# A change to a kernel

A Trainium2 kernel in raw Bass for eight cores. Each change is traced through the code before it is run; then its result is given, and at the end why.

## The inputs

From the reference program:

~~~python
D_MODEL = 1024
BATCH = 8
SEQ = 2048
DEPTH = 1
DEC_BATCH = 128
DEC_SEQ = 4
PAST_LEN = 16384
PAGE_SIZE = 128
D_CONV = D_MODEL
CONV_W = 31
D_POOL = D_MODEL
POOL_WINDOWS = (2, 4, 8, 16)
N_POOL_GROUPS = len(POOL_WINDOWS)
POOL_GROUP = D_POOL // N_POOL_GROUPS
MAX_POOL = max(POOL_WINDOWS)
D_FF = 4 * D_MODEL
N_MOD = 6
D_IN = 2 * D_CONV + D_POOL + 2 * D_MODEL
EPS = 1e-6
kernel_name = "conv_pool_gated_hybrid_step"
def setup_inputs(seed: int = 0) -> dict:
    key = jax.random.key(seed)
    ks = jax.random.split(key, 24)
    f32 = jnp.float32
    nrm = lambda k, shape, s: jax.random.normal(k, shape, f32) * s
    return {
        "x_prompt": nrm(ks[0], (BATCH, SEQ, D_MODEL), 1.0),
        "x_sample": nrm(ks[1], (DEC_BATCH, DEC_SEQ, D_MODEL), 1.0),
        "state_conv": nrm(ks[2], (DEPTH, DEC_BATCH, CONV_W - 1, D_CONV), 1.0),
        "state_pool": nrm(ks[3], (DEPTH, DEC_BATCH, MAX_POOL - 1, D_POOL), 1.0),
        "c_prompt": nrm(ks[4], (BATCH, D_MODEL), 1.0),
        "c_sample": nrm(ks[5], (DEC_BATCH, D_MODEL), 1.0),
        "w_ada": nrm(ks[6], (DEPTH, D_MODEL, N_MOD * D_MODEL), 0.5 * D_MODEL ** -0.5),
        "b_ada": nrm(ks[7], (DEPTH, N_MOD * D_MODEL), 0.01),
        "w_in": nrm(ks[8], (DEPTH, D_MODEL, D_IN), D_MODEL ** -0.5),
        "conv_w": nrm(ks[9], (DEPTH, CONV_W, D_CONV), CONV_W ** -0.5),
        "conv_b": nrm(ks[10], (DEPTH, D_CONV), 0.01),
        "ln_g": 1.0 + nrm(ks[11], (DEPTH, D_CONV), 0.05),
        "ln_b": nrm(ks[12], (DEPTH, D_CONV), 0.01),
        "w_conv_out": nrm(ks[13], (DEPTH, D_CONV, D_MODEL), D_CONV ** -0.5),
        "pool_mix": nrm(ks[14], (DEPTH, N_POOL_GROUPS, POOL_GROUP, POOL_GROUP), POOL_GROUP ** -0.5),
        "pool_scale": 1.0 + nrm(ks[15], (DEPTH, D_POOL), 0.05),
        "w_pool_out": nrm(ks[16], (DEPTH, D_POOL, D_MODEL), D_POOL ** -0.5),
        "w_out": nrm(ks[17], (DEPTH, D_MODEL, D_MODEL), D_MODEL ** -0.5),
        "w_ff1": nrm(ks[18], (DEPTH, D_MODEL, D_FF), D_MODEL ** -0.5),
        "w_ff2": nrm(ks[19], (DEPTH, D_FF, D_MODEL), D_FF ** -0.5),
        "final_g": 1.0 + nrm(ks[20], (D_MODEL,), 0.05),
    }
~~~

## The kernel

This version passes the check below. Parts that the changes do not touch are left out, as marked.

~~~python
import itertools
import numpy as np
from contextlib import ExitStack
import concourse.bass as bass
import concourse.mybir as mybir
from concourse.bass_utils import run_bass_kernel_spmd
F32 = mybir.dt.float32
BF16 = mybir.dt.bfloat16
AF = mybir.ActivationFunctionType
ALU = mybir.AluOpType
D = 1024
NCH = 8
SEQ = 2048
NT = 512
NTILES = SEQ // NT
NS = 16
LS = 4
NW = NS * LS
HC = 30
HP = 15
# ... lines 21 to 26 left out
SH1, SC1, G1, SH2, SC2, G2 = range(6)
CONV_B, LN_G, LN_B, FG = range(4)
# ... lines 29 to 37 left out
class Buf:
    __slots__ = ("name", "last_w", "readers")
    def __init__(self, name):
        self.name = name
        self.last_w = None
        self.readers = []
class Ins:
    __slots__ = ("eng", "fn", "deps", "sig", "cnt", "dma_key", "dma_val", "is_dma", "idx")
class Sched:
# ... lines 47 to 51 left out
    def op(self, eng, fn, reads=(), writes=(), dma_key=None, out_dma=False):
        ins = Ins()
        ins.eng = eng
        ins.fn = fn
        ins.sig = False
        ins.cnt = 0
        ins.is_dma = dma_key is not None
        ins.dma_key = dma_key
        ins.dma_val = 0
        ins.idx = len(self.q[eng])
        if ins.is_dma:
            v = self.dma_cnt.get(dma_key, 0) + 16
            self.dma_cnt[dma_key] = v
            ins.dma_val = v
        deps = {}
        for b in reads:
            if b.last_w is not None:
                deps[id(b.last_w)] = (b.last_w, True)
        for b in writes:
            if b.last_w is not None and id(b.last_w) not in deps:
                deps[id(b.last_w)] = (b.last_w, False)
            for r in b.readers:
                if id(r) not in deps:
                    deps[id(r)] = (r, False)
        final = []
        for d, raw in deps.values():
            if (not d.is_dma) and (not ins.is_dma) and d.eng == eng:
                if eng == "pe":
                    continue
                if not STRICT_SAME_ENGINE:
                    if not raw or ins.idx - d.idx >= SAFE_DIST:
                        continue
            final.append(d)
        ins.deps = final
        for b in reads:
            b.readers.append(ins)
        for b in writes:
            b.last_w = ins
            b.readers = []
        self.q[eng].append(ins)
        if out_dma:
            self.all_dma_out.append(ins)
        return ins
    def emit(self, stack):
# ... lines 96 to 114 left out
        for e in ENGS:
            n = (nsig[e] + EPOCH - 1) // EPOCH
            esems[e] = [stack.enter_context(nc.semaphore(f"s_{e}_{i}")) for i in range(max(n, 1))]
        dsems = {}
        for k in self.dma_cnt:
            dsems[k] = stack.enter_context(nc.semaphore("d_" + "_".join(str(x) for x in k)))
# ... lines 121 to 153 left out
def build_nc():
# ... lines 155 to 163 left out
    sconv = din("sconv", [NS, HC, D])
    spool = din("spool", [NS, HP, D])
# ... lines 166 to 176 left out
    ncs_old = dout("ncs_old", [NS, HC - LS, D])
    nps_old = dout("nps_old", [NS, HP - LS, D])
    ncs_new = dout("ncs_new", [128, NCH * NW])
    nps_new = dout("nps_new", [128, NCH * NW])
    with ExitStack() as st:
        S = Sched(nc)
        def sb(name, shape, dt=F32):
            return st.enter_context(nc.sbuf_tensor(name, list(shape), dt))
        def bufs(name, n):
            return [Buf(f"{name}{i}") for i in range(n)]
# ... lines 187 to 191 left out
        AW = HC + NT
        aext = sb("aext", [128, NCH, AW], BF16); aB = bufs("a", NCH)
        cf = sb("cf", [128, NCH, NT]); cfB = bufs("cf", NCH)
        pooled = sb("pooled", [128, NCH, NT], BF16); plB = bufs("pl", NCH)
        r2f = sb("r2f", [128, 32 * 512 + 256], BF16)
        sg32 = r2f[:].bitcast(F32)
        UW = NT + HP
        cuts = sorted({256 * i for i in range(33)} | {4096 + UW * i for i in range(9)} | {32 * 256 + 128})
        cutB = [(cuts[i], cuts[i + 1], Buf(f"sg{i}")) for i in range(len(cuts) - 1)]
        def segs(lo, hi):
            return [b for a, z, b in cutB if a < hi and z > lo]
        sgB = [segs(512 * i, 512 * (i + 1)) for i in range(17)]
        r2B = [segs(256 * i, 256 * (i + 1)) for i in range(32)]
        s_t = sb("s_t", [128, NCH, NT], BF16); sB = bufs("s", NCH)
        RINGS = {"q": (4, NT), "p": (4, NT + 16), "n": (3, NT)}
        tmps = {r: [(sb(f"t{r}{i}", [128, w]), Buf(f"t{r}{i}")) for i in range(n)] for r, (n, w) in RINGS.items()}
        accN = sb("accN", [128, NT]); accNB = Buf("accN")
        acc1 = sb("acc1", [128, NT]); acc1B = Buf("acc1")
# ... lines 210 to 216 stand in the diff
        scT = sb("scT", [128, NCH, NS + 1], BF16); scB = Buf("scT")
        cw = sb("cw_sb", [128, NCH, CW]); cwB = Buf("cw")
        vecs = sb("vecs", [128, 4, NCH]); vecB = Buf("vecs")
        psc = sb("psc_sb", [128, NCH]); pscB = Buf("psc")
        bT = sb("bT_sb", [128, 48]); bTB = Buf("bT")
        ident = sb("ident", [128, 128]); identB = Buf("ident")
        identb = sb("identb", [128, 128], BF16); identbB = Buf("identb")
        ones = sb("ones", [128, 128]); onesB = Buf("ones")
        oned = sb("oned", [128, 128]); onedB = Buf("oned")
        epst = sb("epst", [128, 1]); epsB = Buf("eps")
        invc = sb("invc", [128, 4, 16]); invB = Buf("invc")
        utail = sb("utail", [128, NCH, HP]); utB = bufs("ut", NCH)
        NSTAT = 6
        stat = [sb(f"stat{i}", [128, 4, 4]) for i in range(NSTAT)]; statB = bufs("stat", NSTAT)
        xs = sb("xs", [128, NCH, NW]); xsB = Buf("xs")
        hs = sb("hs", [128, NCH, NW], BF16); hsB = Buf("hs")
        cfs = sb("cfs", [128, NCH, NW]); cfsB = Buf("cfs")
        pls = sb("pls", [128, NCH, NW], BF16); plsB = Buf("pls")
# ... lines 235 to 255 left out
        def conv_banks(join):
            for i in CVB:
                assert i not in held and (i in lru) != join
                if join:
                    lru.append(i)
                else:
                    lru.remove(i)
        def get_ps(hold=False):
            i = next(b for b in lru if b not in held)
            lru.remove(i)
            lru.append(i)
            if hold:
                held.add(i)
            return psum[i], psB[i]
        def unhold(psb):
            i = psB.index(psb)
            held.discard(i)
            lru.remove(i)
            lru.append(i)
        def get_tmp(r):
            i = rr[r]; rr[r] = (i + 1) % RINGS[r][0]
            return tmps[r][i]
        def get_stat():
            i = rr["stat"]; rr["stat"] = (i + 1) % NSTAT
            return stat[i], statB[i]
        dg_live = set()
# ... lines 282 to 350 left out
        def mm(ps, pB, c0, c1, pairs):
            n = len(pairs)
            for i, (l, lB, r, rB) in enumerate(pairs):
                S.op("pe", lambda e, l=l, r=r, i=i: e.matmul(ps[:, c0:c1], lhsT=l, rhs=r, start=(i == 0), stop=(i == n - 1)),
                     reads=lB + rB, writes=[pB])
        def wcol(slot, k, c, ncols=512):
            return slot[:, k * ncols + c * 128:k * ncols + (c + 1) * 128]
# ... lines 358 to 365 left out
        for hf in range(2):
# ... lines 367 to 411 left out
        def sq_add(state, ap, b):
            if state["n"] == 0:
                state["n"] = 1
                state["first"] = (accN[:, :], accNB)
                S.op("act", lambda e: e.activation(out=accN[:, :], in_=ap, func=AF.Square), reads=[b], writes=[accNB])
                return
            t_, tB_ = get_tmp("q")
            S.op("act", lambda e: e.activation(out=t_[:, 0:NT], in_=ap, func=AF.Square), reads=[b], writes=[tB_])
            acc_add(state, accN, accNB, t_[:, 0:NT], tB_)
        def new_state():
            return {"n": 0, "first": None}
        def make_diag(rst, rB, np_=128, nq=4):
            d, dB = get_dgb()
            S.op("dve", lambda e: e.tensor_tensor(
                out=d[0:np_, 0:nq, 0:np_], in0=ident[0:np_, 0:np_].unsqueeze(1).to_broadcast([np_, nq, np_]),
                in1=rst.unsqueeze(2).to_broadcast([np_, nq, np_]), op=ALU.mult),
                reads=[identB, rB], writes=[dB])
            return d, dB
        def mean_bc(acc, aBuf):
            ps, pB = get_ps(hold=True)
            S.op("pe", lambda e: e.matmul(ps[:, 0:NT], lhsT=oned[:, :], rhs=acc[:, :], start=True, stop=True),
# ... lines 433 to 441 stand in the diff
            return ps, pB
        def mod_half(v, b):
            slot, slB, _ = use_block(("ada", ADA0 + 2 * v + b))
            ps, pB = get_ps()
            for cc in range(4):
                mm(ps, pB, cc * 17, (cc + 1) * 17, [(wcol(slot, k, cc), [slB], scT[:, k, :], [scB]) for k in range(NCH)])
            c0 = v * 8 + b * 4
            S.op("dve", lambda e: e.tensor_tensor(
                out=modT[:, c0:c0 + 4, :], in0=ps[:, 0:68].rearrange("p (c n) -> p c n", n=17),
                in1=bT[:, c0:c0 + 4].unsqueeze(2).to_broadcast([128, 4, 17]), op=ALU.add),
                reads=[pB, bTB], writes=[modB[v]])
            if v == G1:
                S.op("dve", lambda e: e.tensor_scalar(out=modT[:, c0:c0 + 4, :], in0=modT[:, c0:c0 + 4, :],
                                                      scalar1=0.5, scalar2=None, op0=ALU.mult), reads=[modB[v]], writes=[modB[v]])
            if v in (SC1, SC2):
                S.op("dve", lambda e: e.tensor_scalar(out=modT[:, c0:c0 + 4, :], in0=modT[:, c0:c0 + 4, :],
                                                      scalar1=1.0, scalar2=None, op0=ALU.add), reads=[modB[v]], writes=[modB[v]])
        def mcol(v, c):
            return modT[:, v * 8 + c, 0:1]
# ... lines 461 to 466 left out
        def s_rms():
# ... lines 468 to 475 left out
            st_, stB = get_stat()
# ... lines 477 to 486 left out
        def s_norm(dst, dstB, vsc, vsh):
            d, dB = yield from s_rms()
# ... lines 489 to 496 left out
        def s_pool():
# ... lines 498 to 520 left out
        def s_ln():
# ... lines 522 to 531 left out
            st_, stB = ln_small(ps, pB, NW, 1, 1)
# ... lines 533 to 540 left out
            S.op("dve", lambda e: e.tensor_tensor(out=cfs[:], in0=cfs[:], in1=vecs[:, LN_G, :].unsqueeze(2).to_broadcast([128, NCH, NW]),
                                                  op=ALU.mult), reads=[cfsB, vecB], writes=[cfsB])
            S.op("dve", lambda e: e.tensor_tensor(out=cfs[:], in0=cfs[:], in1=vecs[:, LN_B, :].unsqueeze(2).to_broadcast([128, NCH, NW]),
                                                  op=ALU.add), reads=[cfsB, vecB], writes=[cfsB])
            S.op("act", lambda e: e.activation(out=ss[:], in_=cfs[:], func=AF.Silu), reads=[cfsB], writes=[ssB])
        def s_resid(ps, pB, v):
            t_, tB_ = get_tmp("n")
            tv = t_[:, 0:NT].rearrange("p (c n) -> p c n", n=NW)
            S.op("dve", lambda e: e.tensor_tensor(out=v4(tv), in0=v4(psv(ps)), in1=mseq(v), op=ALU.mult), reads=[pB, modB[v]], writes=[tB_])
            S.op("dve", lambda e: e.tensor_tensor(out=xs[:], in0=xs[:], in1=tv, op=ALU.add), reads=[xsB, tB_], writes=[xsB])
        def load_x(t):
            for hf in range(2):
                S.op("sp", lambda e, hf=hf: e.dma_start(out=xT[t % 2][:, hf * 2048:(hf + 1) * 2048],
                                                        in_=xin[t][:, hf * 2048:(hf + 1) * 2048]),
                     writes=xTB[t % 2][4 * hf:4 * hf + 4] + (aesB if t == 1 else []), dma_key=("x", t % 2, hf))
        def norm1(t):
            b = t % 2
            sn = new_state()
            for j in range(NCH):
# ... lines 560 to 566 stand in the diff
                S.op("dve", lambda e, j=j, t_=t_: e.tensor_tensor(out=t_[:, 0:NT], in0=xch(b, j), in1=ps[:, 0:NT], op=ALU.mult),
                     reads=[xTB[b][j], pB], writes=[tB_])
                S.op("act", lambda e, j=j, t_=t_: e.activation(out=h[:, j, :], in_=t_[:, 0:NT], func=AF.Identity,
                                                               bias=mcol(SH1, j), scale=mcol(SC1, j)),
                     reads=[tB_, modB[SH1], modB[SC1]], writes=[hB[j]])
                if j in (1, 3, 5):
                    yield
# ... lines 574 to 580 stand in the diff
                S.op("dve", lambda e, j=j, t_=t_: e.tensor_tensor(out=t_[:, 0:NT], in0=xch(b, j), in1=ps[:, 0:NT], op=ALU.mult),
                     reads=[xTB[b][j], pB], writes=[tB_])
# ... lines 583 to 589 stand in the diff
            b = t % 2
            S.op("sp", lambda e: e.dma_start(out=yo[t][:, j0 * NT:j1 * NT], in_=xT[b][:, j0 * NT:j1 * NT]),
# ... lines 592 to 598 stand in the diff
                    S.op("dve", lambda e, j=j: e.scalar_tensor_tensor(out=xch(b, j), in0=xch(b, j), scalar=vecs[:, FG, j:j + 1],
                                                                      in1=ps[:, 0:NT], op0=ALU.mult, op1=ALU.mult),
                         reads=[xTB[b][j], vecB, pB], writes=[xTB[b][j]])
                    y_out(t, j, j + 1)
                unhold(pB)
                return
            for j in range(NCH):
                S.op("dve", lambda e, j=j: e.scalar_tensor_tensor(out=xch(b, j), in0=xch(b, j), scalar=vecs[:, FG, j:j + 1],
                                                                  in1=ps[:, 0:NT], op0=ALU.mult, op1=ALU.mult),
                     reads=[xTB[b][j], vecB, pB], writes=[xTB[b][j]])
                if j % 2 == 1:
                    y_out(t, j - 1, j + 1)
                    if j < 7:
                        yield
            unhold(pB)
        dgroups = []
        for t_ in range(NTILES):
# ... lines 616 to 636 left out
        def conv_taps_pe(t, j, ps, pB, ntap, sample=None):
# ... lines 638 to 652 left out
        def conv_evict(j, ps, pB, s1, s2):
            S.op("act", lambda e: e.activation(out=cf[:, j, :], in_=ps[:, 0:NT], func=AF.Identity,
                                               bias=vecs[:, CONV_B, j:j + 1], scale=1.0),
# ... lines 656 to 708 left out
        def ln_small(ps, pB, np_, nq, o2):
            st_, stB = get_stat()
# ... lines 711 to 713 left out
            S.op("act", lambda e: e.activation(out=st_[0:np_, 1, 0:nq], in_=st_[0:np_, 0, 0:nq], func=AF.Sqrt, bias=epst[0:np_, 0:1], scale=1.0),
                 reads=[stB, epsB], writes=[stB])
            S.op("dve", lambda e: e.reciprocal(out=st_[0:np_, 2, 0:nq], in_=st_[0:np_, 1, 0:nq]), reads=[stB], writes=[stB])
            S.op("dve", lambda e: e.scalar_tensor_tensor(out=st_[0:np_, 3, 0:nq], in0=ps[0:np_, 0:nq], scalar=-1.0, in1=st_[0:np_, 2, 0:nq],
                                                         op0=ALU.mult, op1=ALU.mult), reads=[pB, stB], writes=[stB])
            return st_, stB
        def ln(t):
            p1, p1B = mean_bc(acc1, acc1B)
            p2, p2B = mean_bc(acc2, acc2B)
            q_, qB_ = get_tmp("q")
            S.op("act", lambda e: e.activation(out=q_[:, 0:NT], in_=p1[:, 0:NT], func=AF.Square), reads=[p1B], writes=[qB_])
            S.op("dve", lambda e: e.tensor_tensor(out=p2[:, 0:NT], in0=p2[:, 0:NT], in1=q_[:, 0:NT], op=ALU.subtract),
                 reads=[p2B, qB_], writes=[p2B])
            yield
            rstd(p2, p2B, bcs[:], bcsB)
            unhold(p2B)
            yield
            for j in range(NCH):
# ... lines 732 to 738 stand in the diff
                     reads=[tB_, vecB], writes=[sB[j]] + (uxsB if t == 0 else []))
                if j < NCH - 1:
                    yield
            unhold(p1B)
        conv_state = {}
        def stage_A(t, hook):
            smp = t == 0
            bg["a"] = 0
            last = t == NTILES - 1
            for b in range(4):
                slot, slB, _ = use_block(("w", B_A + b))
                if smp:
                    sp_, spB = get_ps(hold=True)
                for jj in range(2):
                    j = 2 * b + jj
                    pg, pgB = get_ps()
                    mm(pg, pgB, 0, NT, [(wcol(slot, k, 2 * jj + 1), [slB], h[:, k, :], [hB[k]]) for k in range(NCH)])
# ... lines 756 to 770 left out
                    if smp and jj == 1:
                        unhold(spB)
                        j0 = 2 * b
                        t_, tB_ = get_tmp("n")
                        S.op("act", lambda e, sp_=sp_, t_=t_: e.activation(out=t_[:, 0:128], in_=sp_[:, 128:256], func=AF.Sigmoid),
                             reads=[spB], writes=[tB_])
                        S.op("dve", lambda e, sp_=sp_, t_=t_, j0=j0: e.tensor_tensor(
                            out=a32[:, j0 * NW:(j0 + 2) * NW], in0=sp_[:, 0:128], in1=t_[:, 0:128], op=ALU.mult),
                            reads=[spB, tB_], writes=[a32B])
                        S.op("dve", lambda e, j0=j0: e.tensor_copy(
                            out=aes[:, j0:j0 + 2, :, HC:HC + LS], in_=a32[:, j0 * NW:(j0 + 2) * NW].rearrange("p (c n t) -> p c n t", c=2, t=LS)),
                            reads=[a32B], writes=[aesB[b]])
                    bg["a"] = j + 1
                    if j == 1 and not smp:
                        bg["gen"] = conv_gen(t, new_state(), new_state())
                        bg["rate"] = 0.5
                        bg["credit"] = 0.0
                    if j >= 1:
# ... lines 789 to 794 stand in the diff
        def ue_bufs(i):
            return segs(4096 + i * UW, 4096 + (i + 1) * UW)
        PFIN = {3: 0, 6: 1, 8: 2, 10: 3, 12: 4, 13: 5, 14: 6, 15: 7}
        def pool_chain(j, g, w, ue, ueB, first):
            prev, pvB = ue, ueB
            d = 1
            two = []
            while d < w:
                lo = 2 * d - 1
                if len(two) < 2:
                    two.append(get_tmp("p"))
                nx, nxB = two[0] if (d in (1, 4)) else two[1]
                S.op("pool", lambda e, prev=prev, nx=nx, lo=lo, d=d: e.tensor_tensor(
                    out=nx[:, lo:UW], in0=prev[:, lo:UW], in1=prev[:, lo - d:UW - d], op=ALU.add), reads=pvB, writes=[nxB])
                prev, pvB = nx, [nxB]
                d *= 2
            yield
# ... lines 812 to 829 left out
        def stage_U(t, hook):
            chains = []
# ... lines 832 to 837 left out
            for i, j in enumerate(UORD):
                if i % 4 == 0:
                    slot, slB, _ = use_block(("w", B_U + i // 4))
# ... lines 841 to 874 left out
        def stage_G(t, gi, hook, chains=None):
            smp = t == 0
            bg["rate"] = 0.8
            base = B_GA if gi == 0 else B_GB
            if smp:
                sp_, spB = get_ps(hold=True)
            for j in range(NCH):
                if j % 4 == 0:
                    slot, slB, _ = use_block(("w", base + j // 4))
                pq, pqB = get_ps()
                mm(pq, pqB, 0, NT, [(wcol(slot, k, j % 4), [slB], h[:, k, :], [hB[k]]) for k in range(NCH)])
                ci = gi * 8 + j
                S.op("act", lambda e, ci=ci, pq=pq: e.activation(out=sg32[:, ci * 512:(ci + 1) * 512], in_=pq[:, 0:NT], func=AF.Tanh, scale=0.5),
                     reads=[pqB], writes=sgB[ci])
                if smp:
                    mm(sp_, spB, j * NW, (j + 1) * NW, [(wcol(slot, k, j % 4), [slB], hs[:, k, :], [hsB]) for k in range(NCH)])
                if chains is not None:
                    pool_turn(chains, 8 + j)
                pump(1.73)
                hook(j)
            if smp:
                unhold(spB)
                S.op("act", lambda e: e.activation(out=sgs[:, gi, :], in_=sp_[:, 0:512], func=AF.Tanh, scale=0.5), reads=[spB], writes=[sgsB[gi]])
# ... lines 898 to 919 left out
        def stage_PO(t, hook):
            smp = t == 0
            if smp:
                sp_, spB = get_ps(hold=True)
            for j in range(NCH):
                if j % 4 == 0:
                    if smp:
                        slot, slL, bmerged = merged[j // 4]
                    else:
                        slot, slB, _ = use_block(("w", B_PO + j // 4))
                        slL = [slB]
                pb_, pbB = get_ps()
                mm(pb_, pbB, 0, NT, [(wcol(slot, k, j % 4), slL, pooled[:, k, :], [plB[k]]) for k in range(NCH)])
                sgb = sg32[:, (8 + j) * 512:(9 + j) * 512]
                S.op("dve", lambda e, pb_=pb_, sgb=sgb: e.scalar_tensor_tensor(out=sgb, in0=sgb, scalar=1.0, in1=pb_[:, 0:NT], op0=ALU.add, op1=ALU.mult),
                     reads=[pbB] + sgB[8 + j], writes=sgB[8 + j])
                if smp:
                    mm(sp_, spB, j * NW, (j + 1) * NW, [(wcol(slot, k, j % 4), slL, pls[:, k, :], [plsB]) for k in range(NCH)])
                    if j % 4 == 3:
                        release(bmerged)
                hook(j)
            if smp:
                unhold(spB)
                S.op("dve", lambda e: e.scalar_tensor_tensor(out=sgs[:, 1, :], in0=sgs[:, 1, :], scalar=1.0, in1=sp_[:, 0:512], op0=ALU.add, op1=ALU.mult),
                     reads=[spB, sgsB[1]], writes=[sgsB[1]])
        def stage_CO(t, hook):
            smp = t == 0
            if smp:
                sp_, spB = get_ps(hold=True)
            for j in range(NCH):
                if j % 4 == 0:
                    slot, slB, _ = use_block(("w", B_CO + j // 4))
                pa_, paB = get_ps()
                mm(pa_, paB, 0, NT, [(wcol(slot, k, j % 4), [slB], s_t[:, k, :], [sB[k]]) for k in range(NCH)])
                sga = sg32[:, j * 512:(j + 1) * 512]
                S.op("dve", lambda e, pa_=pa_, sga=sga: e.scalar_tensor_tensor(out=sga, in0=sga, scalar=1.0, in1=pa_[:, 0:NT], op0=ALU.add, op1=ALU.mult),
                     reads=[paB] + sgB[j], writes=sgB[j])
                S.op("pool" if j < 6 else "dve", lambda e, j=j, sga=sga: e.tensor_tensor(out=pooled[:, j, :], in0=sga, in1=sg32[:, (8 + j) * 512:(9 + j) * 512],
                                                                    op=ALU.add), reads=sgB[j] + sgB[8 + j], writes=[plB[j]])
                if smp:
                    mm(sp_, spB, j * NW, (j + 1) * NW, [(wcol(slot, k, j % 4), [slB], ss[:, k, :], [ssB]) for k in range(NCH)])
                hook(j)
            if smp:
                unhold(spB)
                S.op("dve", lambda e: e.scalar_tensor_tensor(out=sgs[:, 0, :], in0=sgs[:, 0, :], scalar=1.0, in1=sp_[:, 0:512], op0=ALU.add, op1=ALU.mult),
                     reads=[spB, sgsB[0]], writes=[sgsB[0]])
                S.op("dve", lambda e: e.tensor_tensor(out=pls[:].rearrange("p c n -> p (c n)"), in0=sgs[:, 0, :], in1=sgs[:, 1, :], op=ALU.add),
                     reads=sgsB, writes=[plsB])
        def stage_O(t, hook):
# ... lines 969 to 973 left out
            for j in range(NCH):
                if j % 4 == 0:
                    slot, slB, _ = use_block(("w", B_O + j // 4))
# ... lines 977 to 988 left out
        def stage_F(t, smp):
            b = t % 2
            bg["rate"] = 0.97
            for jb in range(8):
                slot, slB, _ = use_block(("w", B_F1 + jb))
                if smp and jb % 2 == 0:
                    sp_, spB = get_ps(hold=True)
                for jj in range(4):
                    j = jb * 4 + jj
                    pf, pfB = get_ps()
# ... lines 999 to 1018 left out
            for j in range(NCH):
                slot, slB, _ = use_block(("w", B_F2 + j))
                pw, pwB = get_ps()
                for q in range(4):
                    for k in range(q * 8, q * 8 + 8):
                        S.op("pe", lambda e, k=k, pw=pw, slot=slot: e.matmul(
                            pw[:, 0:NT], lhsT=slot[:, k * 128:(k + 1) * 128], rhs=r2f[:, k * 512:(k + 1) * 512], start=(k == 0), stop=(k == 31)),
                            reads=[slB] + r2B[k], writes=[pwB])
                    pump(1.73)
                S.op("dve", lambda e, j=j, pw=pw: e.scalar_tensor_tensor(out=xch(b, j), in0=pw[:, 0:NT], scalar=mcol(G2, j), in1=xch(b, j),
                                                                         op0=ALU.mult, op1=ALU.add),
                     reads=[pwB, modB[G2], xTB[b][j]], writes=[xTB[b][j]])
                sq_add(sn, xch(b, j), xTB[b][j])
                if smp:
                    mm(sp_, spB, j * NW, (j + 1) * NW,
                       [(slot[:, k * 128:(k + 1) * 128], [slB], r2s[:, k * NW:(k + 1) * NW], [r2sB[k // 8]]) for k in range(32)])
            if smp:
                unhold(spB)
                s_resid(sp_, spB, G2)
        def last_end(t):
            b = t % 2
# ... lines 1040 to 1046 stand in the diff
                return xT[b][:, j * NT + c0:j * NT + c1]
            def sq(first, j, c0, c1, rB, wB):
                if first:
                    S.op("act", lambda e: e.activation(out=accN[:, c0:c1], in_=xv(j, c0, c1), func=AF.Square), reads=rB, writes=wB)
                    return
                t_, tB_ = get_tmp("q")
                S.op("act", lambda e: e.activation(out=t_[:, 0:c1 - c0], in_=xv(j, c0, c1), func=AF.Square), reads=rB, writes=[tB_])
                S.op("pool", lambda e: e.tensor_tensor(out=accN[:, c0:c1], in0=accN[:, c0:c1], in1=t_[:, 0:c1 - c0], op=ALU.add),
                     reads=[tB_] + wB, writes=wB)
            def resid(j, ps, pB, v, c0, c1, rB, wB):
# ... lines 1057 to 1123 stand in the diff
                c0 = hf * H
                for j in range(NCH):
                    slot, slB, _ = o_blk[j // 4]
                    ps, pB = get_ps()
                    mm(ps, pB, 0, H, [(wcol(slot, k, j % 4), [slB], pooled[:, k, c0:c0 + H], [plB[k]]) for k in range(NCH)])
                    resid(j, ps, pB, G1, c0, c0 + H, [xTB[b][j]], [xB[hf][j]])
                    if j < NCH - 1:
# ... lines 1131 to 1156 stand in the diff
                slot, slB, _ = use_block(("w", B_F1 + jb))
                for jj in range(4):
                    j = jb * 4 + jj
                    f1_group(slot, slB, j, 0, NT, [[sB[k], sHB[k]] for k in range(NCH)], r2B[j] + [rHB[j]])
            def f2_group(slot, slB, c0, c1, rd, hook):
                pw, pwB = get_ps()
                n = c1 - c0
                for k in range(32):
                    S.op("pe", lambda e, k=k: e.matmul(pw[:, 0:n], lhsT=slot[:, k * 128:(k + 1) * 128], rhs=r2f[:, k * 512 + c0:k * 512 + c1],
                                                       start=(k == 0), stop=(k == 31)), reads=[slB] + rd(k), writes=[pwB])
                    hook(k)
                return pw, pwB
            both = lambda k: r2B[k] + [rHB[k]]
            for j in range(6):
                slot, slB, _ = use_block(("w", B_F2 + j))
                pw, pwB = f2_group(slot, slB, 0, NT, both, nohook)
# ... lines 1173 to 1192 left out
        def s_final():
            d, dB = yield from s_rms()
# ... lines 1195 to 1201 left out
        def hooks(*acts):
            table = {}
            for j, fn in acts:
                table.setdefault(j, []).append(fn)
            def hook(j):
                for fn in table.get(j, ()):
                    fn()
            return hook
        def step(g):
            return lambda: next(g, None)
# ... lines 1212 to 1252 left out
        def late_loads():
            load_sh(2)
            load_sh(3)
            S.op("sp", lambda e: e.dma_start(out=uxs[:, 0:UTOT], in_=uhist), reads=[aB[3]], writes=sB + uxsB, dma_key=("c", 7))
        def pm_scale():
            for g in range(4):
                for eh in range(2):
                    S.op("act", lambda e, g=g, eh=eh: e.activation(
                        out=pmS[:, g, eh, :], in_=pmF[:, (g * 2 + eh) * 256:(g * 2 + eh + 1) * 256], func=AF.Copy,
                        scale=psc[:, 2 * g + eh:2 * g + eh + 1]), reads=plB + [pscB], writes=pmSB)
        def cv(*js):
            def go():
                for j in js:
                    conv0(j)
            return go
        def md(v, b):
            return lambda: mod_half(v, b)
        stage_A(0, hooks((3, late_loads), (3, cv(0)), (5, md(G1, 0)), (5, cv(1, 2)), (7, md(G1, 1)), (7, pm_scale), (7, cv(3))))
# ... lines 1271 to 1290 stand in the diff
            stage_A(t, hooks(*acts))
            stage_F(t - 1, t == 1)
            n3 = norm3(t - 1)
            acts = []
            if t == 1:
# ... lines 1296 to 1313 stand in the diff
                stage_O(t, hooks((1, step(n1)), (3, step(n1)), (5, step(n1))))
        assert blk["n"] == len(plan), (blk["n"], len(plan))
        S.emit(st)
    return nc
_NC_CACHE = {}
def kernel(x_prompt, x_sample, state_conv, state_pool, c_prompt, c_sample, w_ada, b_ada, w_in,
           conv_w, conv_b, ln_g, ln_b, w_conv_out, pool_mix, pool_scale, w_pool_out, w_out,
# ... lines 1321 to 1398 left out
~~~

## The check

Each version is built for the chip and then run in the instruction-level simulator with its race detector on. The run must end, and the outputs must be finite and agree with the reference within bounds. A version can fail by a data race, a semaphore race, a deadlock, NaN or inf, wrong values, a read of memory that it has not written, or a refusal by the build. The simulator fills memory that was never written with NaN and refuses most reads of bytes that still belong to an earlier tile. The race detector takes semaphore waits and drains, with what follows from them, as order. Queue order serves between TensorE's matmuls and transposes, except in the row-tile case below; on another engine it does not order a compute instruction's write after an earlier compute instruction's read, whatever the distance. It also counts as data races, when nothing orders them, two engines on one PSUM bank and 32-partition quadrant, reads included; two matmuls from different row tiles of one tiling mode into one bank and quadrant; and two Pool instructions in which different Q7 cores both read or both write the same 16 partitions, the cores being counted from each operand's start partition. A wait on an engine's compute instruction covers its earlier compute instructions. Most reads of SBUF or PSUM bytes last written under another tensor's name are refused, padding included.

## Change 1, to the kernel above

~~~diff
--- before.py
+++ after.py
@@ -210,7 +210,7 @@
         acc2 = sb("acc2", [128, NT]); acc2B = Buf("acc2")
         bcs = sb("bcs", [128, NT]); bcsB = Buf("bcs")
         NDGB = 2
-        dgb = [sb(f"dgb{i}", [128, 1, 128]) for i in range(NDGB)]; dgbB = bufs("dgb", NDGB)
+        dgb = [sb(f"dgb{i}", [128, 2, 128]) for i in range(NDGB)]; dgbB = bufs("dgb", NDGB)
         NDG = 2
         dgp = [sb(f"dgp{i}", [128, T_PE, 128], BF16) for i in range(NDG)]; dgpB = [bufs(f"dgp{i}_", T_PE) for i in range(NDG)]
         modT = sb("modT", [128, 48, NS + 1]); modB = bufs("mod", 6)
@@ -433,9 +433,9 @@
                  reads=[onedB, aBuf], writes=[pB])
             return ps, pB
         def rstd(ps, pB, out, oB):
-            S.op("act", lambda e: e.activation(out=ps[:, 0:NT], in_=ps[:, 0:NT], func=AF.Sqrt, bias=epst[:, 0:1], scale=1.0),
+            S.op("act", lambda e: e.activation(out=ps[:, 0:NT], in_=ps[:, 0:NT], func=AF.Ln, bias=epst[:, 0:1], scale=1.0),
                  reads=[pB, epsB], writes=[pB])
-            S.op("dve", lambda e: e.reciprocal(out=out, in_=ps[:, 0:NT]), reads=[pB], writes=[oB])
+            S.op("act", lambda e: e.activation(out=out, in_=ps[:, 0:NT], func=AF.Exp, scale=-0.5), reads=[pB], writes=[oB])
         def rms_bc():
             ps, pB = mean_bc(accN, accNB)
             rstd(ps, pB, ps[:, 0:NT], pB)
@@ -560,7 +560,9 @@
                 sq_add(sn, xch(b, j), xTB[b][j])
                 if j % 2 == 1:
                     yield
-            ps, pB = rms_bc()
+            ps, pB = mean_bc(accN, accNB)
+            yield
+            rstd(ps, pB, ps[:, 0:NT], pB)
             yield
             for j in range(NCH):
                 t_, tB_ = get_tmp("n")
@@ -574,7 +576,9 @@
             unhold(pB)
         def norm2(t):
             b = t % 2
-            ps, pB = rms_bc()
+            ps, pB = mean_bc(accN, accNB)
+            yield
+            rstd(ps, pB, ps[:, 0:NT], pB)
             yield
             for j in range(NCH):
                 t_, tB_ = get_tmp("n")
@@ -583,7 +587,7 @@
                 S.op("act", lambda e, j=j, t_=t_: e.activation(out=s_t[:, j, :], in_=t_[:, 0:NT], func=AF.Identity,
                                                                bias=mcol(SH2, j), scale=mcol(SC2, j)),
                      reads=[tB_, modB[SH2], modB[SC2]], writes=[sB[j]])
-                if j in (1, 3, 5):
+                if j == 3:
                     yield
             unhold(pB)
         def y_out(t, j0, j1):
@@ -592,7 +596,9 @@
                  reads=xTB[b][j0:j1], dma_key=("y", b, j0), out_dma=True)
         def norm3(t):
             b = t % 2
-            ps, pB = rms_bc()
+            ps, pB = mean_bc(accN, accNB)
+            yield
+            rstd(ps, pB, ps[:, 0:NT], pB)
             yield
             if t == NTILES - 1:
                 for j in range(NCH):
@@ -732,7 +738,7 @@
                 t_, tB_ = get_tmp("n")
                 S.op("dve", lambda e, j=j, t_=t_: e.tensor_tensor(out=t_[:, 0:NT], in0=cf[:, j, :], in1=p1[:, 0:NT], op=ALU.subtract),
                      reads=[cfB[j], p1B], writes=[tB_])
-                S.op("dve" if t > 0 and j % 2 else "pool", lambda e, t_=t_: e.tensor_tensor(out=t_[:, 0:NT], in0=t_[:, 0:NT], in1=bcs[:], op=ALU.mult),
+                S.op("pool", lambda e, t_=t_: e.tensor_tensor(out=t_[:, 0:NT], in0=t_[:, 0:NT], in1=bcs[:], op=ALU.mult),
                      reads=[tB_, bcsB], writes=[tB_])
                 S.op("act", lambda e, j=j, t_=t_: e.activation(out=s_t[:, j, :], in_=t_[:, 0:NT], func=AF.Silu,
                                                                bias=vecs[:, LN_B, j:j + 1], scale=vecs[:, LN_G, j:j + 1]),
@@ -789,6 +795,8 @@
                         pump(3.46)
                     hook(j)
             if last:
+                S.op("sp", lambda e: e.dma_start(out=ncs_old, in_=sconv[:, LS:HC, :]), dma_key=("o", 5), out_dma=True)
+                S.op("sp", lambda e: e.dma_start(out=nps_old, in_=spool[:, LS:HP, :]), dma_key=("o", 6), out_dma=True)
                 S.op("sp", lambda e: e.dma_start(out=ncpo, in_=a32[:, 0:NCH * HC]), reads=[a32B], dma_key=("o", 0), out_dma=True)
             if smp:
                 S.op("sp", lambda e: e.dma_start(out=ncs_new, in_=a32[:, :]), reads=[a32B], dma_key=("o", 1), out_dma=True)
@@ -1040,7 +1048,6 @@
             H = NT // 2
             xHB, sHB, rHB = bufs("xh", NCH), bufs("sh", NCH), bufs("rh", 32)
             accH = (accNB, Buf("accNh"))
-            rsH = (bcsB, Buf("bcsh"))
             xB = (xTB[b], xHB)
             s_B = (sB, sHB)
             def xv(j, c0, c1):
@@ -1057,67 +1064,62 @@
                 S.op("dve", lambda e: e.scalar_tensor_tensor(out=xv(j, c0, c1), in0=ps[:, 0:c1 - c0], scalar=mcol(v, j), in1=xv(j, c0, c1),
                                                              op0=ALU.mult, op1=ALU.add), reads=[pB, modB[v]] + rB, writes=wB)
             xtra = [None, None]
-            def stats(hf):
-                ps, pB = get_ps(True)
-                c0 = hf * H
-                t_, tB_ = xtra[hf]
-                S.op("pe", lambda e: e.matmul(ps[:, 0:H], lhsT=oned[:, :], rhs=accN[:, c0:c0 + H], start=True, stop=False),
-                     reads=[onedB, accH[hf]], writes=[pB])
-                S.op("pe", lambda e: e.matmul(ps[:, 0:H], lhsT=oned[:, :], rhs=t_[:, 0:H], start=False, stop=True),
-                     reads=[onedB, tB_], writes=[pB])
-                S.op("act", lambda e: e.activation(out=ps[:, 0:H], in_=ps[:, 0:H], func=AF.Sqrt, bias=epst[:, 0:1], scale=1.0),
-                     reads=[pB, epsB], writes=[pB])
-                S.op("dve", lambda e: e.reciprocal(out=bcs[:, c0:c0 + H], in_=ps[:, 0:H]), reads=[pB], writes=[rsH[hf]])
-                unhold(pB)
             def sq_last(j, hf):
                 c0 = hf * H
                 t_, tB_ = get_tmp("q")
                 S.op("act", lambda e: e.activation(out=t_[:, 0:H], in_=xv(j, c0, c0 + H), func=AF.Square), reads=[xB[hf][j]], writes=[tB_])
                 xtra[hf] = (t_, tB_)
             def n2(hf):
-                stats(hf)
+                ps, pB = get_ps(True)
+                c0 = hf * H
+                x_, xB_ = xtra[hf]
+                S.op("pe", lambda e: e.matmul(ps[:, 0:H], lhsT=oned[:, :], rhs=accN[:, c0:c0 + H], start=True, stop=False),
+                     reads=[onedB, accH[hf]], writes=[pB])
+                S.op("pe", lambda e: e.matmul(ps[:, 0:H], lhsT=oned[:, :], rhs=x_[:, 0:H], start=False, stop=True),
+                     reads=[onedB, xB_], writes=[pB])
+                S.op("act", lambda e: e.activation(out=ps[:, 0:H], in_=ps[:, 0:H], func=AF.Ln, bias=epst[:, 0:1], scale=1.0),
+                     reads=[pB, epsB], writes=[pB])
+                S.op("act", lambda e: e.activation(out=ps[:, 0:H], in_=ps[:, 0:H], func=AF.Exp, scale=-0.5), reads=[pB], writes=[pB])
                 yield
-                c0 = hf * H
                 for j in range(NCH):
-                    if j == 4:
-                        yield
                     t_, tB_ = get_tmp("n")
-                    S.op("dve", lambda e, j=j, t_=t_: e.tensor_tensor(out=t_[:, 0:H], in0=xv(j, c0, c0 + H), in1=bcs[:, c0:c0 + H], op=ALU.mult),
-                         reads=[xB[hf][j], rsH[hf]], writes=[tB_])
-                    if j % 3 == 2:
-                        S.op("pool", lambda e, j=j, t_=t_: e.tensor_scalar(out=s_t[:, j, c0:c0 + H], in0=t_[:, 0:H], scalar1=mcol(SC2, j),
-                                                                           scalar2=mcol(SH2, j), op0=ALU.mult, op1=ALU.add),
-                             reads=[tB_, modB[SH2], modB[SC2]], writes=[s_B[hf][j]])
-                        continue
+                    S.op("dve", lambda e, j=j, t_=t_: e.tensor_tensor(out=t_[:, 0:H], in0=xv(j, c0, c0 + H), in1=ps[:, 0:H], op=ALU.mult),
+                         reads=[xB[hf][j], pB], writes=[tB_])
                     S.op("act", lambda e, j=j, t_=t_: e.activation(out=s_t[:, j, c0:c0 + H], in_=t_[:, 0:H], func=AF.Identity,
                                                                    bias=mcol(SH2, j), scale=mcol(SC2, j)),
                          reads=[tB_, modB[SH2], modB[SC2]], writes=[s_B[hf][j]])
-            ON_POOL = (1, 4, 6)
+                    if j in (1, 3, 5):
+                        yield
+                unhold(pB)
             def n3(hf):
-                stats(hf)
+                ps, pB = get_ps()
+                c0 = hf * H
+                x_, xB_ = xtra[hf]
+                for q in range(2):
+                    S.op("pe", lambda e, q=q: e.matmul(ps[:, q:q + 1], lhsT=accN[:, c0 + q * 128:c0 + (q + 1) * 128], rhs=oned[:, 0:1],
+                                                       start=True, stop=False), reads=[accH[hf], onedB], writes=[pB])
+                    S.op("pe", lambda e, q=q: e.matmul(ps[:, q:q + 1], lhsT=x_[:, q * 128:(q + 1) * 128], rhs=oned[:, 0:1],
+                                                       start=False, stop=True), reads=[xB_, onedB], writes=[pB])
+                st_, stB = get_stat()
+                S.op("act", lambda e: e.activation(out=st_[:, 0, 0:2], in_=ps[:, 0:2], func=AF.Sqrt, bias=epst[:, 0:1], scale=1.0),
+                     reads=[pB, epsB], writes=[stB])
+                S.op("dve", lambda e: e.reciprocal(out=st_[:, 1, 0:2], in_=st_[:, 0, 0:2]), reads=[stB], writes=[stB])
+                d, dB = make_diag(st_[:, 1, 0:2], stB, 128, 2)
                 yield
-                c0 = hf * H
-                pre = {}
-                if hf == 1:
-                    for j in ON_POOL:
-                        t_, tB_ = get_tmp("n")
-                        pre[j] = (t_, tB_)
-                        S.op("act", lambda e, j=j, t_=t_: e.activation(out=t_[:, 0:H], in_=xv(j, c0, c0 + H), func=AF.Copy, scale=vecs[:, FG, j:j + 1]),
-                             reads=[xB[hf][j], vecB], writes=[tB_])
+                dg_live.discard(dgbB.index(dB))
+                pb, pbB = get_ps(True)
+                S.op("pe", lambda e: e.matmul(pb[:, 0:H], lhsT=ones[:, :], rhs=d[:, 0:2, :].rearrange("p q n -> p (q n)"), start=True, stop=True),
+                     reads=[onesB, dB], writes=[pbB])
                 for j in range(NCH):
-                    if j in pre:
-                        t_, tB_ = pre[j]
-                        S.op("pool", lambda e, j=j, t_=t_: e.tensor_tensor(out=xv(j, c0, c0 + H), in0=t_[:, 0:H], in1=bcs[:, c0:c0 + H], op=ALU.mult),
-                             reads=[tB_, rsH[hf]], writes=[xB[hf][j]])
-                    else:
-                        S.op("dve", lambda e, j=j: e.scalar_tensor_tensor(out=xv(j, c0, c0 + H), in0=xv(j, c0, c0 + H), scalar=vecs[:, FG, j:j + 1],
-                                                                          in1=bcs[:, c0:c0 + H], op0=ALU.mult, op1=ALU.mult),
-                             reads=[xB[hf][j], vecB, rsH[hf]], writes=[xB[hf][j]])
+                    S.op("dve", lambda e, j=j: e.scalar_tensor_tensor(out=xv(j, c0, c0 + H), in0=xv(j, c0, c0 + H), scalar=vecs[:, FG, j:j + 1],
+                                                                      in1=pb[:, 0:H], op0=ALU.mult, op1=ALU.mult),
+                         reads=[xB[hf][j], vecB, pbB], writes=[xB[hf][j]])
                     if j % 2 == 1:
                         S.op("sp", lambda e, j=j: e.dma_start(
                             out=yo[t].rearrange("p (c n) -> p c n", n=NT)[:, j - 1:j + 1, c0:c0 + H],
                             in_=xT[b][:].rearrange("p (c n) -> p c n", n=NT)[:, j - 1:j + 1, c0:c0 + H]),
                             reads=xB[hf][j - 1:j + 1], dma_key=("yh", hf, j), out_dma=True)
+                unhold(pbB)
             o_blk = [use_block(("w", B_O + i), keep=True) for i in range(2)]
             na, nb = n2(0), n2(1)
             for hf in range(2):
@@ -1131,26 +1133,38 @@
                         sq(j == 0, j, c0, c0 + H, [xB[hf][j]], [accH[hf]])
                     else:
                         sq_last(j, hf)
-                    if hf == 1 and j in (2, 6):
+                    if hf == 1 and j in (1, 6):
                         next(na)
             for i in range(2):
                 release(o_blk[i][2])
-            next(na, None)
+            for _ in na:
+                pass
             f_blk = [use_block(("w", B_F1 + i), keep=True) for i in range(2)]
+            def f1_evict(pf, pfB, j, c0, c1, wr):
+                n = c1 - c0
+                S.op("act", lambda e: e.activation(out=pf[:, 0:n], in_=pf[:, 0:n], func=AF.Relu), reads=[pfB], writes=[pfB])
+                S.op("act", lambda e: e.activation(out=r2f[:, j * 512 + c0:j * 512 + c1], in_=pf[:, 0:n], func=AF.Square), reads=[pfB], writes=wr)
             def f1_group(slot, slB, j, c0, c1, rd, wr):
                 pf, pfB = get_ps()
-                n = c1 - c0
-                mm(pf, pfB, 0, n, [(wcol(slot, k, j % 4), [slB], s_t[:, k, c0:c1], rd[k]) for k in range(NCH)])
-                S.op("act", lambda e: e.activation(out=pf[:, 0:n], in_=pf[:, 0:n], func=AF.Relu), reads=[pfB], writes=[pfB])
-                S.op("act", lambda e: e.activation(out=r2f[:, j * 512 + c0:j * 512 + c1], in_=pf[:, 0:n], func=AF.Square), reads=[pfB], writes=wr)
+                mm(pf, pfB, 0, c1 - c0, [(wcol(slot, k, j % 4), [slB], s_t[:, k, c0:c1], rd[k]) for k in range(NCH)])
+                f1_evict(pf, pfB, j, c0, c1, wr)
             for hf in range(2):
-                for i in range(2):
-                    for jj in range(4):
-                        j = i * 4 + jj
-                        f1_group(f_blk[i][0], f_blk[i][1], j, hf * H, (hf + 1) * H, [[s_B[hf][k]] for k in range(NCH)],
-                                 r2B[j] if hf == 0 else [rHB[j]])
-                        if hf == 0 and j in (0, 3, 5):
-                            next(nb, None)
+                c0, c1 = hf * H, (hf + 1) * H
+                six = [get_ps() for _ in range(5)]
+                for k in range(NCH):
+                    for j, (pf, pfB) in enumerate(six):
+                        slot, slB, _ = f_blk[j // 4]
+                        S.op("pe", lambda e, k=k, j=j, pf=pf, slot=slot, c0=c0, c1=c1: e.matmul(
+                            pf[:, 0:H], lhsT=wcol(slot, k, j % 4), rhs=s_t[:, k, c0:c1], start=(k == 0), stop=(k == NCH - 1)),
+                            reads=[slB, s_B[hf][k]], writes=[pfB])
+                    if hf == 0 and k == 2:
+                        next(nb)
+                for j, (pf, pfB) in enumerate(six):
+                    f1_evict(pf, pfB, j, c0, c1, r2B[j] if hf == 0 else [rHB[j]])
+                    if hf == 0:
+                        next(nb, None)
+                for j in range(5, 8):
+                    f1_group(f_blk[1][0], f_blk[1][1], j, c0, c1, [[s_B[hf][k]] for k in range(NCH)], r2B[j] if hf == 0 else [rHB[j]])
             for i in range(2):
                 release(f_blk[i][2])
             for jb in range(2, 8):
@@ -1271,20 +1285,18 @@
         chains = stage_U(0, hooks((3, md(SC2, 0)), (3, cv(4)), (7, md(SC2, 1)), (7, cv(5))))
         lns, lnp = s_ln(), ln(0)
         mg0, mg1 = merge_po(0), merge_po(1)
-        S.op("sp", lambda e: e.dma_start(out=ncs_old, in_=sconv[:, LS:HC, :]), dma_key=("o", 5), out_dma=True)
-        S.op("sp", lambda e: e.dma_start(out=nps_old, in_=spool[:, LS:HP, :]), dma_key=("o", 6), out_dma=True)
         stage_G(0, 0, hooks((0, cv(6)), (3, md(SH2, 0)), (3, cv(7)), (7, md(SH2, 1))), chains)
-        stage_G(0, 1, hooks((0, step(lns)), (2, s_pool), (2, step(lns)), (3, lambda: conv_banks(True)), (3, step(lnp)), *[(j, step(mg0)) for j in (3, 4, 5, 6)],
-                            (5, step(lnp)), (6, step(lnp)), (7, step(lnp)), (7, step(mg1))))
+        stage_G(0, 1, hooks((1, step(lns)), (2, s_pool), (3, step(lns)), (4, lambda: conv_banks(True)), (4, step(lnp)), *[(j, step(mg0)) for j in (2, 3, 4, 5)],
+                            (5, step(lnp)), (6, step(lnp)), (7, step(lnp)), (6, step(mg1)), (7, step(mg1))))
         load_x(1)
         n1 = norm1(1)
-        stage_PO(0, hooks(*[(j, step(mg1)) for j in range(3)], *[(j, step(lnp)) for j in range(6)], *[(j, step(n1)) for j in (1, 3, 5, 7)]))
-        stage_CO(0, hooks((3, step(n1)), (7, step(n1))))
+        stage_PO(0, hooks(*[(j, step(mg1)) for j in range(2)], *[(j, step(lnp)) for j in range(6)], *[(j, step(n1)) for j in (1, 3, 5, 7)]))
+        stage_CO(0, hooks((3, step(n1)), (4, step(n1)), (7, step(n1))))
         stage_O(0, hooks((1, step(n1)), (3, step(n1)), (5, step(n1))))
         for t in range(1, NTILES):
+            conv_banks(False)
             n2 = norm2(t - 1)
-            conv_banks(False)
-            acts = [(0, step(n2))] + [(j, step(n2)) for j in ((2, 3, 4, 5) if t > 1 else (2, 2, 3, 4))]
+            acts = [(0, step(n2)), (1, step(n2)), (2, step(n2)), (3, step(n2))]
             if t == 1:
                 sn2 = s_norm(ss, ssB, SC2, SH2)
                 acts += [(0, step(sn2)), (3, step(sn2)), (5, step(sn2))]
@@ -1296,18 +1308,18 @@
                 sf = s_final()
                 acts += [(3, step(sf)), (4, step(sf)), (7, step(sf))]
             chains = stage_U(t, hooks(*acts))
-            stage_G(t, 0, hooks((6, step(n3))), chains)
+            stage_G(t, 0, hooks((5, step(n3)), (6, step(n3))), chains)
             drain()
             conv_banks(True)
             lnp = ln(t)
             last = t == NTILES - 1
             n1 = iter(()) if last else norm1(t + 1)
-            acts = [(0, step(n3)), (1, step(lnp)), (1, step(n3)), (2, step(lnp)), (2, step(n3)), (3, step(n3))] + [(j, step(lnp)) for j in (4, 5, 6, 7)]
+            acts = [(0, step(n3)), (1, step(lnp)), (2, step(lnp)), (1, step(n3)), (2, step(n3)), (3, step(n3))] + [(j, step(lnp)) for j in (4, 5, 6, 7)]
             if not last:
                 acts.append((4, lambda t=t: load_x(t + 1)))
             stage_G(t, 1, hooks(*acts))
             stage_PO(t, hooks(*[(j, step(lnp)) for j in range(4)], *[(j, step(n1)) for j in (1, 3, 5, 7)]))
-            stage_CO(t, hooks((4, step(n1)), (7, step(n1))))
+            stage_CO(t, hooks((4, step(n1)), (5, step(n1)), (7, step(n1))))
             if last:
                 last_end(t)
             else:
~~~

### Trace

1. The diff, hunk by hunk.
 - `dgb`: `[128,1,128]` becomes `[128,2,128]`, F32, two buffers, +512 B each.
 - `rstd`: Sqrt on ACT plus DVE reciprocal become Ln plus Exp(scale -0.5), both on ACT.
 - norm1, norm2, norm3: `rms_bc()` is split into `mean_bc`, yield, `rstd`; norm2 keeps one inner yield, at j == 3.
 - `ln`: the multiply by `bcs` is always on Pool.
 - stage_A: when `last`, the DRAM copies `ncs_old` and `nps_old` are issued there; they leave the top level.
 - last_end: `stats`, `rsH` and the `bcs` use go. n2 keeps its rstd in a held bank; n3 makes a [128,2] statistic, a diagonal and a broadcast matmul.
 - last_end F1: five k-interleaved groups, then three ordinary groups, per half.
 - Driver: hook positions of lns, mg0, mg1, lnp, n1, n2, n3; `conv_banks(False)` moves one line up.

2. `dgb`. Growth is 1024 B per partition; the total cannot be formed because the weight slots are in left-out lines. The new use is `make_diag(st_[:, 1, 0:2], stB, 128, 2)`, writing `d[0:128, 0:2, 0:128]`: exactly the new shape. Existing uses with nq 1 touch slice 0 only.

3. `rstd` values. Input is a mean of squares or a variance, plus eps from `epst`. Exp(-0.5·ln(v+eps)) = (v+eps)^-0.5. For `ln`, the argument is E[x²]-mean², the same argument that Sqrt took, and it must be positive enough there too. The conv output variance is of order one, so rounding cannot bring it near zero. The Trainium skill's ScalarE page gives fits with small ULP errors and has one set with both functions; loads are placed by the back end. Finite and accurate.

4. `rstd` order. Ln has `reads=[pB, epsB], writes=[pB]`; Exp has `reads=[pB]`, one or so positions later on ACT. Does a same-engine RAW get a wait? Under `if not STRICT_SAME_ENGINE`, `if not raw or ins.idx - d.idx >= SAFE_DIST: continue` would drop, of the RAWs, only distant ones; the removed neighbours in `ln_small` and `f1` (Relu then Square on ACT) rest on the same rule at distance 1. SAFE_DIST is in left-out lines, but Relu then Square at distance 1 has the identical form and memory. In-place Exp on PSUM is fp32, legal. `bcs` is now written by ACT; its Pool readers wait through `bcsB`, and the next writer waits for those readers, a cross-engine dependency that is never dropped.

5. norm1 by count. Yields: j=1,3,5,7 (steps 1-4), step 5 mean, step 6 rstd, step 7 j=0,1, step 8 j=2,3, step 9 j=4,5, step 10 j=6,7 and unhold. Calls: PO hooks 1,3,5,7; CO three (3,4,7 at t=0; 4,5,7 later); O 1,3,5. That is 10. Does accN get overwritten before the mean? The mean is emitted in CO, before stage_O's `sq_add` work. Closed.

6. norm2. Steps: mean, rstd, j=0..3, j=4..7 with unhold: 4. Calls: hooks 0,1,2,3. `s_t` is complete before stage_F. Its mean is still at A's hook 0, ahead of stage_F's squares. norm2 is lazy, so exchanging `conv_banks(False)` with its creation changes nothing.

7. norm3(t-1), t-1 ≤ 2. Steps: mean, rstd, then pairs 01, 23, 45, 67: 6. Calls: stage_G(t,0) hooks 5, 6, then G1 hooks 0,1,2,3: 6. The held bank crosses `conv_banks(True)`, which asserts `i not in held` for CVB; the bank came from `lru` while CVB was out of it, so it cannot be one of CVB. n1 does not write accN until PO, after norm3's mean. At the next `conv_banks(False)`, n1, n3 and lnp are all finished, so nothing is held.

8. Tile 0 driver. lns keeps two calls (1,3); mg0 keeps four (2-5); mg1 four (G1 hooks 6,7, PO 0,1). lnp: G1 4,5,6,7 plus six in PO = 10; `ln` has mean, rstd, eight chunks = 10. merged[0] is needed at PO j=0, merged[1] at j=4: both done. The block plan and merge_po are left out. mg0's first step still lies between the B_GB uses at j=0 and j=4; mg1's first still after j=4. mg0's second step moves from after the j=4 use to before it; whether it takes a block there is not printed. ln(0)'s chunk writes to `s_t` with `uxsB` begin at hook 6, after s_pool at hook 2.

9. `ln` on Pool. Operands `t_` and `bcs` are both SBUF. p1 in PSUM is read by DVE only in the loop; its earlier ACT Square read is before the DVE subtract, which waits on `qB_`. No bank conflict.

10. The moved DMAs touch only DRAM: inputs never written, outputs written once each, keys ("o",5) and ("o",6) used once, since `last` holds for t=3 only. They keep `out_dma=True`.

11. last_end n2(0). xtra[0] is set at hf=0, j=7. At hf=1, j=0 takes no q tmp, j=1 takes the next slot of four, then `next(na)` emits the reads: not overwritten. Second call at j=6 does chunks 0,1; `for _ in na` finishes and unholds. Its PSUM reader is DVE alone, with one PSUM input.

12. n2(1) and `s_t`. sHB is a fresh Buf, so does its write miss CO's PE reads of columns 256:512? Every na write of `sB[j]` on ACT waits for those readers, and all nb writes now follow on ACT; nb also waits for its own statistics matmul, later in PE order than CO. Closed.

13. F1 banks. Five `get_ps()` without hold, then at k==2 `next(nb)` takes a sixth with hold. Is it one of the five? Each `get_ps` moves its bank to the back, so the head is an untouched bank, given at least six; PSUM has eight, and CVB has rejoined. No step in the evict loop takes a bank. nb has 5 steps: stats, 01, 23, 45, 67; calls: one at k==2 and five with a default. Each of the five accumulates in its own bank, so start flags do not clear one another. j=4 uses `f_blk[1]`, column 0; j=5..7 follow. rHB writes at hf=1 come after the ACT waits made for `r2B[j]` at hf=0.

14. n3. `ps[:, q:q+1]`: q=0 start and stop, then q=1 start. The second start clears bits, not data, per the Trainium skill's PSUM page, and group 0 is finished. out[n] = sum over partitions of accN and x_ times 1/D, which is right. The stat slice is 0:2 of 4. Diagonal times ones gives rstd[n] on all partitions, 256 columns. DVE multiplies x by FG and by one PSUM operand. `dg_live.discard` follows the yield and precedes the read by emission, and `dB` tracks the bytes. Still one yield, so the left-out callers' step count holds. The unheld `ps` is fully consumed before the yield.

15. Weighing: no race, uninitialised read or illegal operand is found. The riskiest new access is the upper-half `s_t` write by nb under sHB, closed by the na writes with `writes=[s_B[hf][j]]` on the same engine. What remains is the unseen merge_po against the block plan and the small SBUF growth. The forecast is a pass.

Verdict before the run: it passes the check (chance of passing: 86 in 100).

### Result

The version passed the check. It also gave the right result on a Trainium2 chip.

## Why change 1 passed

A near version failed with a data race:

~~~text
RaceCondition: Single-core race (core 0)
WRITE(s_t) without proper synchronization with prior op READ(s_t) which is PE instruction #5883, but this WRITE is only synchronized with PE instructions through #5882.
Prior Instruction I-6903 :  PE Matmult out=[dt.float32@ps5_set:[[512, 128], [1, 256]]] in=[dt.bfloat16@s_t_set+3840:[[4096, 128], [1, 256]], dt.bfloat16@ring2_set+3584:[[4096, 128], [1, 128]]] start_tensor_calc=False stop_tensor_calc=True tile_size=(128, 128) tile_position=(0, 0)  update:S[s_pe_0]++1
[cut]
~~~

From that version to this one:

~~~diff
--- before.py
+++ after.py
@@ -1155,5 +1155,5 @@
                     for j, (pf, pfB) in enumerate(six):
                         slot, slB, _ = f_blk[j // 4]
-                        S.op("pe", lambda e, k=k, j=j, pf=pf, slot=slot: e.matmul(
+                        S.op("pe", lambda e, k=k, j=j, pf=pf, slot=slot, c0=c0, c1=c1: e.matmul(
                             pf[:, 0:H], lhsT=wcol(slot, k, j % 4), rhs=s_t[:, k, c0:c1], start=(k == 0), stop=(k == NCH - 1)),
                             reads=[slB, s_B[hf][k]], writes=[pfB])
~~~

`S.op` only stores the lambda; its `e.matmul(...)` call is made later, from the queue. In the five-group loop the next trip of `for hf in range(2)` rebinds `c0, c1`. The line that holds is `slot=slot, c0=c0, c1=c1: e.matmul(`. It freezes columns 0:256 for the first half, matching `reads=[slB, s_B[hf][k]]`.

The near version lacks that binding. The first-half matmuls of that loop therefore read columns 256:512 while declaring `sB`. The message shows this: `s_t_set+3840` is 7*512+256, so k=7 in the upper half. `ring2_set+3584` is 7*512, a weight column with `j % 4` equal to 0.

The likely pair is the j=4, k=7 matmul of the first half and `nb`'s upper-half write of chunk 7. That write is issued after the eviction of j=3, whose Relu waits for j=3's last matmul. The j=4 matmul comes next on the PE queue, which fits #5882 against #5883. `nb` records the write under `sHB[7]`, so no wait on that reader is made.

With the binding, the read starts at 3584 and ends before 3840, disjoint from the write. The rule comes from the code: dependencies follow the declared `Buf`, while addresses follow the lambda's late values.

The trace in hindsight. Steps 12 and 13 decided it, but neither tests when `c0, c1` are evaluated, the place the near version broke.

Step 4 is false: "the removed neighbours in `ln_small` and `f1`". `ln_small` is not removed, and its Sqrt feeds a DVE reciprocal. Relu then Square was moved.

Step 3: "gives fits with small ULP errors". `exp` has a budget of 400 and no figure is given for `Ln`.

Step 11: "Its PSUM reader is DVE alone". ACT's Ln and Exp also read that bank, ordered by `pB`.

Step 15 calls the upper-half `s_t` write by `nb` under `sHB` a "new access". The kernel before the change already made that write under `s_B[hf][j]`. What is new is its place among the interleaved matmuls, and that all of it is on ACT.

Left-out lines carried steps 4 (SAFE_DIST), 5 (`sq_add` in stage_O), 8 (merge_po) and 13 (bank list). Step 3's variance was a guess. The pass settles the block plan and the space for `dgb`.

To carry over. When a change adds a loop that queues lambdas for later emission, check that every loop-dependent name in each lambda is bound as a default or comes in as a parameter of a helper that makes the lambda, as in `f1_evict`, and that the resulting slice matches the buffers declared in `reads` and `writes`.
